# A change to a kernel

A Trainium2 kernel in raw Bass. Each change is traced through the code before it is run; then its result is given, and at the end why.

## The inputs

From the reference program:

~~~python
D_MODEL = 1024
BATCH = 1
SEQ = 128
DEPTH = 4
DEC_BATCH = 1
DEC_SEQ = 128
PAST_LEN = 128
GRID_W = 64
N_MIXERS = 3
N_POOL_LAYERS = (DEPTH + 2) // 3
N_ATTN_LAYERS = (DEPTH + 1) // 3
N_FOURIER_LAYERS = DEPTH // 3
POOL_WINDOWS = (2, 4, 8, 16)
POOL_GROUPS = 4
POOL_CH = D_MODEL // POOL_GROUPS
HEAD_DIM = 64
N_HEADS = D_MODEL // HEAD_DIM
WIN_ROWS = 8
WIN_COLS = 16
FOURIER_GROUPS = 4
N_EXPERTS = 16
N_EXPERT_GROUPS = 4
EXPERTS_PER_GROUP = N_EXPERTS // N_EXPERT_GROUPS
TOP_K = 2
D_EXPERT = 512
EPS = 1e-6
ATTN_SCALE = HEAD_DIM ** -0.5
kernel_name = 'hybrid_pool_natten_fourier_moe_dit_step'
_drawn_inputs = setup_inputs
def setup_inputs(seed: int = 0) -> dict:
    key = jax.random.key(seed)
    kk = jax.random.split(key, 24)
    D = D_MODEL
    def nrm(k, shape, s):
        return jax.random.normal(k, shape, jnp.float32) * s
    return {
        'x_prompt': nrm(kk[0], (BATCH, SEQ, D), 1.0),
        'x_sample': nrm(kk[1], (DEC_BATCH, DEC_SEQ, D), 1.0),
        'cache_k': nrm(kk[2], (DEC_BATCH, N_ATTN_LAYERS, PAST_LEN, N_HEADS, HEAD_DIM), 1.0),
        'cache_v': nrm(kk[3], (DEC_BATCH, N_ATTN_LAYERS, PAST_LEN, N_HEADS, HEAD_DIM), 1.0),
        'c': nrm(kk[4], (DEC_BATCH, D), 1.0),
        'c_ctx': nrm(kk[5], (D,), 1.0),
        'ada_w': nrm(kk[6], (DEPTH, D, 6 * D), 0.5 * D ** -0.5),
        'ada_b': nrm(kk[7], (DEPTH, 6 * D), 0.01),
        'norm1_g': 1.0 + nrm(kk[8], (DEPTH, D), 0.1),
        'norm2_g': 1.0 + nrm(kk[9], (DEPTH, D), 0.1),
        'pool_w': nrm(kk[10], (N_POOL_LAYERS, POOL_GROUPS, POOL_CH, POOL_CH), POOL_CH ** -0.5),
        'pool_scale': 1.0 + nrm(kk[11], (N_POOL_LAYERS, D), 0.1),
        'attn_wqkv': nrm(kk[12], (N_ATTN_LAYERS, D, 3 * D), D ** -0.5),
        'attn_wo': nrm(kk[13], (N_ATTN_LAYERS, D, D), D ** -0.5),
        'attn_rpb': nrm(kk[14], (N_ATTN_LAYERS, N_HEADS, 2 * WIN_ROWS - 1, 2 * WIN_COLS - 1), 0.1),
        'fourier_w': nrm(kk[15], (N_FOURIER_LAYERS, D, D), D ** -0.5),
        'router_w': nrm(kk[16], (D, N_EXPERTS), D ** -0.5),
        'router_b': nrm(kk[17], (N_EXPERTS,), 0.01),
        'moe_w_gate': nrm(kk[18], (DEPTH, N_EXPERTS, D, D_EXPERT), D ** -0.5),
        'moe_w_up': nrm(kk[19], (DEPTH, N_EXPERTS, D, D_EXPERT), D ** -0.5),
        'moe_w_down': nrm(kk[20], (DEPTH, N_EXPERTS, D_EXPERT, D), D_EXPERT ** -0.5),
        'final_norm_g': 1.0 + nrm(kk[21], (D,), 0.1),
    }
def setup_inputs(seed=0):
    import zlib
    import numpy as np
    out = dict(_drawn_inputs(seed))
    spreads = {}
    factors = {}
    for name, (base, spread) in spreads.items():
        noise = np.random.default_rng([zlib.crc32(name.encode()), seed]).standard_normal(out[name].shape)
        drawn = base * np.exp(spread * noise) if base else spread * noise
        out[name] = __import__('jax').numpy.asarray(drawn.astype(out[name].dtype))
    for name, factor in factors.items():
        out[name] = (out[name] * factor).astype(out[name].dtype)
    return out
~~~

## The kernel

This version passes the check below. Parts that the changes do not touch are left out, as marked.

~~~python
from contextlib import ExitStack
import numpy as np
import concourse.bass as bass
from concourse import mybir
F32 = mybir.dt.float32
F32R = mybir.dt.float32r
I32 = mybir.dt.int32
ALU = mybir.AluOpType
ACT = mybir.ActivationFunctionType
AX_X = mybir.AxisListType.X
P = 128
D = 1024
DB = D // P
SEQ = 128
NSEQ = 2
T = NSEQ * SEQ
DEPTH = 4
HEADS = 16
HD = 64
PAIRS = HEADS // 2
E = 16
GROUP = 4
# ... lines 23 to 34 left out
NU = len(UNITS)
# ... lines 36 to 55 left out
PE_ONEHOT_TURN, PE_GATES = 12, 13
ONEHOT_COPIED, GATES_COPIED = 16, 15
NEXT_ONEHOT = 24
PE_GATHER = {NU - 7: [0], NU - 6: [1], NU - 5: [2, 3], NU - 4: [4], NU - 3: [5], NU - 2: [6], NU - 1: [7]}
# ... lines 60 to 65 stand in the diff
ADA_PER = ADA_CHUNKS // NG
ADA_SLOTS = 2
PE_ADA = {7: 0, 15: 1, 22: 2, 28: 3, 34: 4, 40: 5}
PE_ADA_TURN = {11: 0, 18: 1, 25: 2, 31: 3, 37: 4, 43: 5}
# ... lines 70 to 79 left out
def host_constants():
# ... lines 81 to 85 left out
    base[:, C_HALVES:C_HALVES + SLOTS] = (i[:, None] % SLOTS) == np.arange(SLOTS)[None, :]
    base[:, C_IOTA:C_IOTA + P] = (i % SLOTS)[None, :]
    base[:, C_LIMITS:C_LIMITS + 3] = SLOTS * np.arange(1, 4)[None, :]
    j = np.arange(GROUP)
    base[:, C_BEFORE:C_BEFORE + 16] = (j[None, :] < j[:, None]).reshape(1, 16)
    base[:, C_AFTER:C_AFTER + 16] = (j[None, :] > j[:, None]).reshape(1, 16)
    pool = np.zeros((P, 4, P), np.float32)
# ... lines 93 to 99 stand in the diff
    ok = (cq[None, :] >= start[:, None]) & (cq[None, :] < start[:, None] + WIN_COLS)
    attn[:, 0, :] = np.where(ok, 0.0, MASKED)
    attn[i, 1, (i // GRID_W) * GRID_W + GRID_W - 1 - cq] = 1.0
    four = np.zeros((P, 2 * P + 2 * 512), np.float32)
    wn = 2 * np.pi * np.outer(i, i) / SEQ
    four[:, 0:P] = np.cos(wn) / np.sqrt(SEQ)
    four[:, P:2 * P] = -np.sin(wn) / np.sqrt(SEQ)
    c = np.arange(256)
    wc = 2 * np.pi * np.outer(c, c) / 256
    both = np.concatenate([np.cos(wc), np.sin(wc)], axis=1) / 16.0
    four[:, 2 * P:] = both.reshape(2, P, 512).transpose(1, 0, 2).reshape(P, 1024)
    return {"k_base": base, "k_pool": pool.reshape(P, 512), "k_attn": attn.reshape(P, 256), "k_four": four}
def build(nc, x_prompt, x_sample, cache_k, cache_v, c, c_ctx, ada_w, ada_b, norm1_g, norm2_g, pool_w,
# ... lines 113 to 116 left out
    with ctx:
        def sb(name, shape, dt=F32, stack=ctx):
            return stack.enter_context(nc.sbuf_tensor(name, shape, dt))
        def sem(name):
            return ctx.enter_context(nc.semaphore(name))
        xT = sb("xT", [P, DB, T])
        hT = sb("hT", [P, DB, T])
# ... lines 124 to 133 left out
        amul = sb("amul", [P, DB, NSEQ])
        pcoef = sb("pcoef", [P, DB, NSEQ])
        ms = sb("ms", [P, T])
        rstd = sb("rstd", [P, T])
        newton = sb("newton", [P, T])
# ... lines 139 to 148 left out
        before = const[:, C_BEFORE:C_BEFORE + 16]
        after = const[:, C_AFTER:C_AFTER + 16]
# ... lines 151 to 169 left out
        with ExitStack() as mix:
# ... lines 171 to 176 left out
            ckT = sb("ckT", [P, DB, SEQ], F32, mix)
            knew = sb("knew", [P, D], F32, mix)
            bias = sb("bias", [P, HEADS, P], F32, mix)
            oT = sb("oT", [P, DB, T], F32, mix)
            soft = sb("soft", [P, 2, 2, 3 * P], F32, mix)
            pT = sb("pT", [P, 2, 2, 3 * P], F32, mix)
            kattn = sb("kattn", [P, 2, P], F32, mix)
            mstat = sb("mstat", [P, 2, 3, 4], F32, mix)
            rpad = sb("rpad", [HEADS, 3, P], F32, mix)
# ... lines 186 to 194 stand in the diff
            sb("work3", [P, DB, T], F32, mix3)
            sb("wm3", [P, WM_RING, DB, WM_COLS], F32, mix3)
            ftok = sb("ftok", [P, NSEQ, 4, 512], F32, mix3)
            fT = sb("fT", [P, DB, T], F32, mix3)
            kfour = sb("kfour", [P, 2 * P + 1024], F32, mix3)
        with ExitStack() as mix4:
            sb("work4", [P, DB, T], F32, mix4)
# ... lines 202 to 220 left out
        ps = ctx.enter_context(nc.psum_tensor("ps", [P, 8, 512], F32))
        B_G, B_U, B_Y, B_T, B_A, B_M = 0, 1, 2, 4, 5, 7
        bias_dram = nc.dram_tensor("bias_rows", [HEADS, 3, P], F32, kind="Internal").ap()
# ... lines 224 to 228 left out
        s_xq = sem("s_xq")
        s_sq = sem("s_sq")
        s_ss = sem("s_ss")
        s_ms = sem("s_ms")
        s_rt = sem("s_rt")
        s_n1 = sem("s_n1")
        s_n2 = sem("s_n2")
        s_hq = sem("s_hq")
# ... lines 237 to 252 left out
        s_ga = sem("s_ga")
        s_gev = sem("s_gev")
        s_god = sem("s_god")
# ... lines 256 to 270 left out
        s_ada = sem("s_ada")
        s_adac = sem("s_adac")
        s_adat = sem("s_adat")
# ... lines 274 to 281 stand in the diff
        s_qkve = sem("s_qkve")
        s_qkvo = sem("s_qkvo")
        s_bias = sem("s_bias")
        s_pad = sem("s_pad")
        s_flip = sem("s_flip")
        s_biass = sem("s_biass")
# ... lines 288 to 306 left out
        KINDS = [l % 3 for l in range(DEPTH)]
# ... lines 308 to 310 left out
        KC_AFTER = [32, 80, 96, 128]
        def quarter(t, q):
            return t[:, 2 * q:2 * q + 2, :]
        def per_token(v, q):
            return v[:, 2 * q:2 * q + 2, :].unsqueeze(3).to_broadcast([P, 2, NSEQ, SEQ])
        def by_seq(t):
            return t.rearrange("p d (s t) -> p d s t", s=NSEQ)
# ... lines 318 to 321 left out
        def _(sp):
# ... lines 323 to 326 left out
            def load_units(l, e, q):
                kind, _, i = UNITS[2 * q]
                slot = q % RAW
                if kind == "gu":
                    rows = slice(i * P, (i + 2) * P)
                    for n, w in enumerate((moe_w_gate, moe_w_up)):
                        sp.dma_start(raw[:, slot, :, n * F:(n + 1) * F],
                                     w[l, e, rows, :].rearrange("(b p) f -> p b f", p=P)).then_inc(s_raw[slot], 16)
# ... lines 335 to 343 left out
            for l in range(DEPTH):
                def group(k):
                    it = base + k
# ... lines 347 to 353 left out
                    for q in range(PAIR_LOADS):
                        if q in ADA_LOADED:
                            ada_chunk(ADA_LOADED[q])
                        sp.wait_ge(s_lo, it * NU + 2 * q + 2)
# ... lines 358 to 372 left out
        def _(pool):
# ... lines 374 to 393 left out
            for dst, src in loads:
                pool.dma_start(dst, src).then_inc(s_load, 16)
            def weight_tile(name, i):
# ... lines 397 to 399 left out
                src = {"qkv": attn_wqkv, "wo": attn_wo, "four": fourier_w}[name][0]
                pool.dma_start(wm[:, n % WM_RING, :, :],
                               src.rearrange("(b p) n -> p b n", p=P)[:, :, i * WM_COLS:(i + 1) * WM_COLS]
                               ).then_inc(s_wm[n % WM_RING], 16)
            for l in range(DEPTH):
                pool.wait_ge(s_xq, 4 * (2 * l) + 4)
                if KINDS[l] == 0:
                    j = l // 3
                    if l == 0:
# ... lines 409 to 416 stand in the diff
                    pool.dma_start(kattn[:, :, :], k_attn).then_inc(s_kc, 16)
                    pool.dma_start(ck[:, :], cache_k[0, 0].rearrange("m h d -> m (h d)")).then_inc(s_kc, 16)
                    pool.dma_start(cv[:, :], cache_v[0, 0].rearrange("m h d -> m (h d)")).then_inc(s_kc, 16)
                    nc.gpsimd.memset(rpad[:, :, :], 0.0).then_inc(s_pad, 1)
                    pool.wait_ge(s_pad, 1)
                    pool.dma_start(rpad[:, :, 48:79], attn_rpb[0, :, WIN_ROWS - 2:WIN_ROWS + 1, :]).then_inc(s_bias, 16)
                    pool.wait_ge(s_bias, 16)
                    pool.dma_start(bias_dram, rpad[:, :, :]).then_inc(s_bias, 16)
                    pool.wait_ge(s_bias, 32)
                    for r in range(2):
                        for kr in range(2):
                            src = bass.AP(tensor=bias_dram.tensor, offset=(kr - r + 1) * P,
# ... lines 429 to 431 left out
                            pool.dma_start(dst, src).then_inc(s_bias, 16)
# ... lines 433 to 442 left out
                else:
                    pool.dma_start(kfour[:, :], k_four).then_inc(s_kc, 16)
# ... lines 445 to 447 left out
                nc.gpsimd.memset(hT[:, :, :], 0.0).then_inc(s_acc0, 1)
# ... lines 449 to 452 left out
        def _(ac):
            ac.wait_ge(s_vecs, 1)
            nc.scalar.activation(cact[:, :, :], cond.rearrange("p (s b) -> p s b", s=NSEQ), ACT.Silu).then_inc(s_cact, 1)
            def ada_copy(count):
                ac.wait_ge(s_ada, count + 1)
                ac.wait_ge(s_adat, count - (ADA_CHUNKS - 6))
                nc.scalar.activation(ada_row[0:NSEQ, :], ps[0:NSEQ, B_M, T:T + ADA_COLS], ACT.Copy).then_inc(s_adac, 1)
            def copy_first(a, b):
                for chunk in range(a * MOD_CHUNKS, b * MOD_CHUNKS):
                    ac.wait_ge(s_ada, chunk + 1)
                    nc.scalar.activation(ada_rows[:, chunk * ADA_COLS:(chunk + 1) * ADA_COLS],
                                         ps[0:NSEQ, B_M, T:T + ADA_COLS], ACT.Copy).then_inc(s_adac, 1)
            def norm(n):
                for q in range(4):
                    ac.wait_ge(s_xq, 4 * n + q + 1)
                    if n == 0 and q == 0:
                        ac.wait_ge(s_xt, 4)
                    nc.scalar.activation(quarter(work, q), quarter(xT, q), ACT.Square).then_inc(s_sq, 1)
                ac.wait_ge(s_ms, n + 1)
                nc.scalar.activation(rstd[:, :], ms[:, :], ACT.Sqrt).then_inc(s_rt, 1)
            def router(l):
# ... lines 474 to 478 left out
                for b in range(4):
                    ac.wait_ge(s_tok, 4 * l + b + 1)
                    nc.scalar.activation(h_hi[:, b // 2, (b % 2) * 512:(b % 2 + 1) * 512], ps[:, b, :],
                                         ACT.Copy).then_inc(s_thi, 1)
            def mixer_attention():
                for t in range(0, 12, 2):
                    ac.wait_ge(s_wmu, t + 1)
                    bank = ps[:, t % 4, :]
                    if t < 8:
                        dst = quarter(work if t < 4 else kT, t % 4)
                        nc.scalar.activation(dst, bank.rearrange("p (d t) -> p d t", d=2), ACT.Copy).then_inc(s_qkve, 1)
                    else:
                        nc.scalar.activation(vtok[:, :, (t - 8) * 256:(t - 7) * 256],
                                             bank.rearrange("p (s n) -> p s n", s=NSEQ), ACT.Copy).then_inc(s_qkve, 1)
                for b in range(4):
# ... lines 494 to 496 left out
                    nc.scalar.activation(dst, ps[:, 4 + b, :], ACT.Copy).then_inc(s_kts, 1)
                def exps(hp):
                    ac.wait_ge(s_max, hp + 1)
                    for e in range(2):
                        for part, (a, b) in enumerate(((0, P), (P, 3 * P))):
                            v = soft[:, hp % 2, e, a:b]
                            nc.scalar.activation(v, v, ACT.Exp, bias=mstat[:, hp % 2, 1, 2 * e + part:2 * e + part + 1],
                                                 accum_out=mstat[:, hp % 2, 2, 2 * e + part:2 * e + part + 1]
                                                 ).then_inc(s_exp, 1)
                def copy_turned(hp):
                    ac.wait_ge(s_pt2, hp + 1)
                    if hp >= 2:
# ... lines 509 to 518 stand in the diff
                    nc.scalar.activation(ftok[:, b // 4, b % 4, :], ps[:, b, :], ACT.Copy).then_inc(s_f1e, 1)
                for g in range(4):
                    ac.wait_ge(s_f2, g + 1)
                    nc.scalar.activation(quarter(fT, g), ps[:, g, :].rearrange("p (d t) -> p d t", d=2),
                                         ACT.Copy).then_inc(s_f2s, 1)
            base = 0
# ... lines 525 to 531 stand in the diff
                    mixer_fourier()
                norm(2 * l + 1)
                if l == 0:
                    copy_first(4, 5)
# ... lines 536 to 549 stand in the diff
                            ac.wait_ge(s_gcs, it + 1)
                        if e % 2 == 0:
                            ac.wait_ge(s_comb, it8 + (4 * l + 4 + 2 * e))
                    for b in range(2):
                        nc.scalar.activation(y_hi[:, e % 2, b * 512:(b + 1) * 512], ps[:, B_Y + b, :], ACT.Copy,
# ... lines 555 to 561 stand in the diff
                    it = ac.snap(base + k)
                    it8 = ac.snap(it * 8)
                    it48 = ac.snap(it * NU)
                    gi = ac.snap(it + l)
                    following = ac.snap(it + (l + 1))
                    def split_hi(u):
                        slot = (u // 2) % RAW
                        if u % 2 == 0:
                            ac.wait_ge(s_raw[slot], it * (32 * PAIR_LOADS // RAW) + 32 * (u // 2 // RAW + 1))
                        ac.wait_ge(s_unit, it48 + (u + 1))
                        nc.scalar.activation(w_hi[:, u % RING, :], raw[:, slot, u % 2, :], ACT.Copy).then_inc(s_hi, 1)
                    for u in range(NU):
                        split_hi(u)
                        if u in GU_COPIED:
                            e = GU_COPIED[u]
                            ac.wait_ge(s_unit, it48 + (RING + END_GU[e] + 1))
                            ac.wait_ge(s_turn, it * GROUP + e + GRANT)
                            for b in range(2):
                                nc.scalar.activation(gu[:, b * F:(b + 1) * F], ps[:, B_G + b, :], ACT.Copy).then_inc(s_gus, 1)
                        if u == ONEHOT_COPIED:
                            for b in range(2):
                                ac.wait_ge(s_oht, it * 2 + (b + 1))
                                nc.scalar.activation(onehotT[:, 2 * b:2 * b + 2, :], ps[:, B_A + b, :].rearrange(
                                    "p (e t) -> p e t", e=2), ACT.Copy).then_inc(s_ohs, 1)
                        if u in SILU:
                            e = SILU[u]
                            ac.wait_ge(s_turn, it * GROUP + (e + 1) + GRANT)
# ... lines 589 to 595 stand in the diff
                            output_hi(OUTPUT_HI[u], it48, it8, it)
                        if u in GATHERED_EVEN:
                            gathered(following, GATHERED_EVEN[u])
                        if u in ADA_COPIED and l < DEPTH - 1:
                            ada_copy(it * ADA_PER + (ADA_CHUNKS + ADA_COPIED[u]))
                base = ac.snap(base + n * NG)
                gathered(base + l, DB - 2)
                output_hi(3, base * NU, None, None)
            norm(2 * DEPTH)
            for b in range(4):
                ac.wait_ge(s_yt, b + 1)
                nc.scalar.activation(xio[:, b // 2, (b % 2) * 512:(b % 2 + 1) * 512], ps[:, b, :], ACT.Copy).then_inc(s_yts, 1)
        @block.vector
        def _(v):
            links = [0]
            def link(ins):
                links[0] += 1
                ins.then_inc(s_link, 1)
                v.wait_ge(s_link, links[0])
# ... lines 615 to 618 left out
            for q in range(4):
                v.wait_ge(s_xt, q + 1)
                v.tensor_copy(quarter(xT, q), ps[:, q, :].rearrange("p (d t) -> p d t", d=2)).then_inc(s_xq, 1)
            v.wait_ge(s_vecs, 2)
            def store_ada(layer, chunk, count):
# ... lines 624 to 626 left out
                v.tensor_tensor(m.rearrange("p (n s) -> p n s", s=NSEQ),
                                ps[:, B_M, 0:2 * ADA_NB].rearrange("p (n s) -> p n s", s=NSEQ),
                                bb.unsqueeze(2).to_broadcast([P, ADA_NB, NSEQ]), ALU.add).then_inc(s_adas, 1)
            def store_first(a, b):
                for n in range(a, b):
                    v.wait_ge(s_adat, n + 1)
                    v.tensor_tensor(mod(0, n), ps[:, MOD_BANK[n], 0:2 * DB].rearrange("p (n s) -> p n s", s=NSEQ),
                                    adab[:, n * DB:(n + 1) * DB].unsqueeze(2).to_broadcast([P, DB, NSEQ]),
                                    ALU.add).then_inc(s_adas, 1)
                v.wait_ge(s_adas, b)
# ... lines 637 to 665 stand in the diff
                        v.wait_ge(s_n2, 4 * n + q + 1)
                        v.tensor_tensor(h, h, per_token(shift, q), ALU.add).then_inc(s_hq, 1)
            def residual(src, coef, q):
                for d in range(2):
                    for s in range(NSEQ):
                        x = xT[:, 2 * q + d, s * SEQ:(s + 1) * SEQ]
                        ins = v.scalar_tensor_tensor(x, src(d, s), coef[:, 2 * q + d, s:s + 1], x, ALU.mult, ALU.add)
                ins.then_inc(s_xq, 1)
            def residual_from_banks(done, before, coef, first_bank):
                for q in range(4):
                    v.wait_ge(done, before + q + 1)
                    bank = ps[:, first_bank + q, :]
# ... lines 678 to 716 stand in the diff
                    if t < 8:
                        dst = quarter(work if t < 4 else kT, t % 4)
                        v.tensor_copy(dst, bank.rearrange("p (d t) -> p d t", d=2)).then_inc(s_qkvo, 1)
# ... lines 720 to 725 stand in the diff
                    if hp >= 2:
                        v.wait_ge(s_pt2, hp - 1)
                    else:
                        v.wait_ge(s_biass, 4)
                    banks = ps[:, 2 * par:2 * par + 2, 0:3 * P]
                    v.tensor_scalar(soft[:, par, :, 0:P], banks[:, :, 0:P], SCALE, None, ALU.mult)
                    v.tensor_scalar(soft[:, par, :, 2 * P:3 * P], banks[:, :, 2 * P:3 * P], SCALE, None, ALU.mult)
                    link(v.scalar_tensor_tensor(soft[:, par, :, P:2 * P], banks[:, :, P:2 * P], SCALE,
                                                bias[:, 2 * hp:2 * hp + 2, :], ALU.mult, ALU.add))
                    v.tensor_reduce(mstat[:, par, 0, 0:4:2], soft[:, par, :, 0:P], AX_X, ALU.max)
                    link(v.tensor_reduce(mstat[:, par, 0, 1:4:2], soft[:, par, :, P:3 * P], AX_X, ALU.max))
                    v.tensor_scalar(mstat[:, par, 1, :], mstat[:, par, 0, :], -1.0, None, ALU.mult).then_inc(s_max, 1)
                def normalise(hp):
                    par = hp % 2
                    v.wait_ge(s_exp, 4 * hp + 4)
                    link(v.reciprocal(mstat[:, par, 0, :], mstat[:, par, 2, :]))
                    for part, (a, b) in enumerate(((0, P), (P, 3 * P))):
                        r = mstat[:, par, 0, part:4:2].unsqueeze(2).to_broadcast([P, 2, b - a])
                        ins = v.tensor_tensor(soft[:, par, :, a:b], soft[:, par, :, a:b], r, ALU.mult)
                    ins.then_inc(s_prob, 1)
                def copy_output(hp):
# ... lines 747 to 758 stand in the diff
                for b in range(1, 8, 2):
                    v.wait_ge(s_f1, b + 1)
                    v.tensor_copy(ftok[:, b // 4, b % 4, :], ps[:, b, :]).then_inc(s_f1o, 1)
                residual_from_banks(s_wmu, WM_AT[("four", 0)], mod(l, 2), 0)
            def router(l):
                v.wait_ge(s_sig, l + 1)
                sc = r_sc[:, :, :]
                link(v.tensor_tensor(r_sel[:, :, :].rearrange("p (s g) e -> p s (g e)", s=NSEQ), sc,
# ... lines 767 to 769 left out
                for i in range(3):
                    m = 3 - i
                    ins = v.tensor_tensor(r_pair[:, :, at:at + m], sel[:, :, i:i + 1].to_broadcast([P, NSEQ * NG, m]),
# ... lines 773 to 793 left out
                mask = r_mask[:, :, :]
                v.tensor_tensor(mask.rearrange("p s (g e) -> p (s g) e", e=GROUP), r_rank[:, :, :],
                                best.unsqueeze(2).to_broadcast([P, NSEQ * NG, GROUP]), ALU.mult).then_inc(s_mask, 1)
# ... lines 797 to 803 left out
                for b in range(4):
                    v.wait_ge(s_thi, 4 * l + b + 1)
                    piece = (slice(None), b // 2, slice((b % 2) * 512, (b % 2 + 1) * 512))
                    v.tensor_tensor(h_lo[piece], ps[:, b, :], h_hi[piece].bitcast(F32), ALU.subtract).then_inc(s_tlo, 1)
# ... lines 808 to 819 left out
                v.tensor_scalar(rounds[:, l:l + 1], r_cnt[:, 4:5], 1.0, None, ALU.add).then_inc(s_rounds, 1)
                v.wait_ge(s_rounds, l + 1)
            base = 0
            for l in range(DEPTH):
# ... lines 824 to 829 left out
                def onehots(group, g):
                    pos = posx[:, :, :, :].rearrange("p k s e -> p (k s e)")[:, bass.ds(group * 8, 8)]
                    v.tensor_tensor(onehot[:, :, :, :].rearrange("p s e c -> p (s e) c"),
                                    iota.unsqueeze(1).to_broadcast([P, 8, P]),
# ... lines 834 to 843 stand in the diff
                        piece = (slice(None), e % 2, slice(b * 512, (b + 1) * 512))
                        v.scalar_tensor_tensor(y_lo[piece], ps[:, B_Y + b, :], gcol[:, e:e + 1],
                                               y_hi[piece].bitcast(F32), ALU.mult, ALU.subtract).then_inc(s_ylo, 1)
                def add_up(q, count):
                    v.wait_ge(s_comb, count)
                    h = quarter(hT, q)
                    v.tensor_tensor(h, h, ps[:, B_A + q % 2, :].rearrange("p (d t) -> p d t", d=2),
                                    ALU.add).then_inc(s_acc, 1)
                v.wait_ge(s_posx, 2)
# ... lines 853 to 859 stand in the diff
                    it = v.snap(base + k)
                    it8 = v.snap(it * 8)
                    it48 = v.snap(it * NU)
# ... lines 863 to 865 left out
                    gi = v.snap(it + l)
                    following = v.snap(it + (l + 1))
                    def split_lo(u):
                        v.wait_ge(s_hi, it48 + (u + 1))
                        v.tensor_tensor(w_lo[:, u % RING, :], raw[:, (u // 2) % RAW, u % 2, :],
                                        w_hi[:, u % RING, :].bitcast(F32), ALU.subtract).then_inc(s_lo, 1)
                    for u in range(NU):
# ... lines 873 to 875 left out
                        if u == GATES_COPIED:
                            v.wait_ge(s_gc, it + 1)
                            v.tensor_copy(gcol[:, :], ps[:, B_Y, 0:GROUP]).then_inc(s_gcs, 1)
                        if u in HIDDEN:
                            e = HIDDEN[u]
                            v.wait_ge(s_silu, it * GROUP + (e + 1))
                            v.tensor_tensor(act[:, :], sg[:, :], ps[:, B_T, FB * SLOTS:2 * FB * SLOTS],
                                            ALU.mult).then_inc(s_prod, 1)
                            v.wait_ge(s_prod, it * GROUP + (e + 1) + GRANT)
                            v.wait_ge(s_unit, it48 + (RING + (END_DN[e - 1] + 1 if e else 0)))
                            a3 = act[:, :].rearrange("p (b s) -> p b s", b=FB)
                            v.tensor_copy(a_hl[:, :, 0:SLOTS], a3).then_inc(s_ahi, 1)
                            v.wait_ge(s_ahi, it * GROUP + (e + 1))
                            v.tensor_tensor(a_hl[:, :, SLOTS:2 * SLOTS], a3, a_hl[:, :, 0:SLOTS].bitcast(F32),
                                            ALU.subtract).then_inc(s_alo, 1)
# ... lines 891 to 916 left out
        def _(pe):
# ... lines 918 to 958 left out
            def router(l):
                n = 2 * l + 1
                for s in range(NSEQ):
                    for b in range(DB):
                        if s == 0 and b % 2 == 0:
                            pe.wait_ge(s_hq, 4 * n + b // 2 + 1)
# ... lines 965 to 967 left out
                for b in range(4):
                    s, half = b // 2, b % 2
# ... lines 970 to 981 left out
                pe.matmul(ps[:, B_M, 2 * E:3 * E], ones, r_mask[:, 1, :], start=False, stop=True).then_inc(s_pos, 1)
            def mixer_pool(l):
                if l == 0:
# ... lines 985 to 1005 stand in the diff
                        pe.wait_ge(s_hq, 4 * (2 * l) + 4)
                    pe.wait_ge(s_wm[n % WM_RING], 16 * (n // WM_RING + 1))
                    if t >= 4:
# ... lines 1009 to 1012 left out
                    for d in range(2):
                        for b in range(DB):
                            if t < 8:
                                lhs, rhs = wm[:, n % WM_RING, b, d * P:(d + 1) * P], hT[:, b, :]
                            else:
# ... lines 1018 to 1023 stand in the diff
                        j = 4 * (b % 2) + i
                        src = ck[:, j * P:(j + 1) * P] if b < 2 else kT[:, j, 0:SEQ]
                        if b == 2 and i == 0:
                            pe.wait_ge(s_qkve, 4)
                            pe.wait_ge(s_qkvo, 4)
                        mm = pe.transpose(ps[:, 4 + b, i * P:(i + 1) * P], src, ident)
# ... lines 1030 to 1033 left out
                def scores(hp):
                    if hp >= 2:
                        pe.wait_ge(s_max, hp - 1)
                    for e in range(2):
                        rows = slice(e * HD, (e + 1) * HD)
                        bank = ps[:, 2 * (hp % 2) + e, :]
# ... lines 1040 to 1071 left out
                pe.wait_ge(s_os, PAIRS)
# ... lines 1073 to 1082 left out
            def mixer_fourier(l):
                pe.wait_ge(s_kc, KC_AFTER[l])
                chan = kfour[:, 2 * P:].rearrange("p (b n) -> p b n", b=2)
                for b8 in range(8):
                    s, g = b8 // 4, b8 % 4
                    pe.wait_ge(s_hq, 4 * (2 * l) + g + 1)
# ... lines 1089 to 1105 left out
            for l in range(DEPTH):
# ... lines 1107 to 1112 left out
                (mixer_pool, mixer_attention, mixer_fourier)[KINDS[l]](l)
# ... lines 1114 to 1116 left out
                    pe.wait_ge(s_adac, 4 * MOD_CHUNKS)
                norm(2 * l + 1)
                pe.wait_ge(s_ms, 2 * l + 2)
                if l == 0:
# ... lines 1121 to 1132 stand in the diff
                def combine(pair, q):
                    for d in range(2):
                        n2 = 0
                        for e in range(2):
                            for y in (y_hi, y_lo):
                                mm = pe.matmul(ps[:, B_A + q % 2, d * T:(d + 1) * T],
# ... lines 1139 to 1142 left out
                def combine_last(q, it8, gi):
                    if q == 0:
                        pe.wait_ge(s_ylo, it8 + (2 * l + 2 + GRANT))
                    if q < 2:
                        pe.wait_ge(s_god if q else s_gev, gi * 4 + 4)
                    else:
                        pe.wait_ge(s_acc, it8 + (4 * l + q - 1 + GRANT))
                    combine(1, q)
                pe.wait_ge(s_rounds, l + 1)
                pe.wait_ge(s_tlo, 4 * l + 4)
# ... lines 1153 to 1159 stand in the diff
                    it = pe.snap(base + k)
                    it4 = pe.snap(it * 4)
                    it8 = pe.snap(it * 8)
                    it48 = pe.snap(it * NU)
                    gi = pe.snap(it + l)
                    following = pe.snap(it + (l + 1))
                    def gate_up_unit(e, b):
                        u = FIRST[("gu", e)] + b
                        if e == 0:
                            pe.wait_ge(s_god if b % 2 else s_gev, gi * 4 + (b // 2 + 1))
                        if b == 0:
                            pe.wait_ge(s_gus, it8 + 2 * e + GRANT)
                        pe.wait_ge(s_lo, it48 + (u + 1 + RAW_CREDIT))
# ... lines 1173 to 1177 left out
                    def down_unit(e, b):
                        u = FIRST[("dn", e)] + b
                        if b == 0:
                            pe.wait_ge(s_alo, it4 + (e + 1))
                            pe.wait_ge(s_ylo, it8 + (2 * l + 2 + 2 * e + GRANT))
                            if e == 0:
                                pe.wait_ge(s_gcs, it + 1)
                        pe.wait_ge(s_lo, it48 + (u + 1 + RAW_CREDIT))
# ... lines 1186 to 1190 left out
                    def turn(e):
                        pe.wait_ge(s_gus, it8 + (2 * e + 2) + GRANT)
# ... lines 1193 to 1197 left out
                    def turn_onehots():
                        pe.wait_ge(s_acc, it8 + (4 * l + 4 + GRANT))
# ... lines 1200 to 1249 left out
            for b in range(4):
                s, half = b // 2, b % 2
# ... lines 1252 to 1279 left out
~~~

## The check

Each version is built for the chip and then run in the instruction-level simulator with its race detector on. The run must end, and the outputs must be finite and agree with the reference within bounds. A version can fail by a data race, a semaphore race, a deadlock, NaN or inf, wrong values, a read of memory that it has not written, or a refusal by the build. The simulator fills memory that was never written with NaN and refuses most reads of bytes that still belong to an earlier tile. The race detector takes semaphore waits and drains, with what follows from them, as order. Queue order serves between TensorE's matmuls and transposes, except in the row-tile case below; on another engine it does not order a compute instruction's write after an earlier compute instruction's read, whatever the distance. It also counts as data races, when nothing orders them, two engines on one PSUM bank and 32-partition quadrant, reads included; two matmuls from different row tiles of one tiling mode into one bank and quadrant; and two Pool instructions in which different Q7 cores both read or both write the same 16 partitions, the cores being counted from each operand's start partition. A wait on an engine's compute instruction covers its earlier compute instructions. Most reads of SBUF or PSUM bytes last written under another tensor's name are refused, padding included.

## Change 1, to the kernel above

~~~diff
--- before.py
+++ after.py
@@ -60,6 +60,7 @@
 GATHERED_EVEN = {NU - 4: 0, NU - 2: 2, NU - 1: 4}
 GATHERED_ODD = {NU - 4: 1, NU - 2: 3, NU - 1: 5}
 LAST_EVEN, LAST_ODD = 1, 0
+FIRST_GATHER_BANKS = [2, 3, 5, 6, 4, 7, 5, 6]
 ADA_COLS = 256
 ADA_NB = ADA_COLS // P
 ADA_CHUNKS = 6 * D // ADA_COLS
@@ -93,7 +94,8 @@
     for g, win in enumerate((2, 4, 8, 16)):
         lo = np.clip(i - win // 2, 0, SEQ)
         hi = np.clip(i - win // 2 + win, 0, SEQ)
-        pool[:, g, :] = (1.0 / (hi - lo))[None, :]
+        inside = (i[:, None] >= lo[None, :]) & (i[:, None] < hi[None, :])
+        pool[:, g, :] = inside / (hi - lo)[None, :] - np.eye(P)
     attn = np.zeros((P, 2, P), np.float32)
     cq = i % GRID_W
     start = np.clip(cq - WIN_COLS // 2, 0, GRID_W - WIN_COLS)
@@ -186,9 +188,7 @@
         with ExitStack() as mix2:
             work2 = sb("work2", [P, DB, T], F32, mix2)
             ada_rows = sb("ada_rows", [NSEQ, 6 * D], F32, mix2)
-            zpad = sb("zpad", [P, DB, NSEQ, 144], F32, mix2)
-            wsum = sb("wsum", [P, DB, NSEQ, 144], F32, mix2)
-            poolT = sb("poolT", [P, DB, T], F32, mix2)
+            ztok = sb("ztok", [P, 4, NSEQ, 256], F32, mix2)
             kpool = sb("kpool", [P, 4, P], F32, mix2)
             wp = sb("wp", [P, 4, 2, 256], F32, mix2)
         with ExitStack() as mix3:
@@ -274,8 +274,9 @@
         s_posx = sem("s_posx")
         s_adas = sem("s_adas")
         s_kc = sem("s_kc")
-        s_pz = sem("s_pz")
-        s_pt = sem("s_pt")
+        s_z = sem("s_z")
+        s_ze = sem("s_ze")
+        s_zo = sem("s_zo")
         s_mix = sem("s_mix")
         s_wm = [sem(f"s_wm{k}") for k in range(WM_RING)]
         s_wmu = sem("s_wmu")
@@ -409,8 +410,6 @@
                         pool.wait_ge(s_vecs, 2)
                     pool.dma_start(kpool[:, :, :], k_pool).then_inc(s_kc, 16)
                     pool.dma_start(wp[:, :, :, :], pool_w[j].rearrange("g (b p) d -> p g b d", p=P)).then_inc(s_kc, 16)
-                    nc.gpsimd.memset(zpad[:, :, :, 0:8], 0.0).then_inc(s_pz, 1)
-                    nc.gpsimd.memset(zpad[:, :, :, 136:144], 0.0).then_inc(s_pz, 1)
                 elif KINDS[l] == 1:
                     for i in range(3):
                         weight_tile("qkv", i)
@@ -509,10 +508,17 @@
                         ac.wait_ge(s_o, hp - 1)
                     nc.scalar.activation(pT[:, hp % 2, :, :], ps[:, 4:6, 0:3 * P], ACT.Copy).then_inc(s_pts, 1)
                 exps(0)
+                exps(1)
                 for hp in range(PAIRS):
-                    if hp + 1 < PAIRS:
-                        exps(hp + 1)
                     copy_turned(hp)
+                    if hp + 2 < PAIRS:
+                        exps(hp + 2)
+            def mixer_pool(l):
+                j = l // 3
+                for g in range(0, 4, 2):
+                    ac.wait_ge(s_z, 4 * j + g + 1)
+                    nc.scalar.activation(ztok[:, g, :, :].rearrange("p s n -> p (s n)"), ps[:, g, :],
+                                         ACT.Copy).then_inc(s_ze, 1)
             def mixer_fourier():
                 for b in range(0, 8, 2):
                     ac.wait_ge(s_f1, b + 1)
@@ -525,7 +531,11 @@
             for l in range(DEPTH):
                 norm(2 * l)
                 if l == 0:
-                    copy_first(0, 4)
+                    copy_first(0, 3)
+                if KINDS[l] == 0:
+                    mixer_pool(l)
+                if l == 0:
+                    copy_first(3, 4)
                 if KINDS[l] == 1:
                     mixer_attention()
                 if KINDS[l] == 2:
@@ -536,14 +546,17 @@
                 router(l)
                 if l == 0:
                     copy_first(5, 6)
-                def gathered(gi, db):
+                def gathered(gi, db, bank=None):
                     ac.wait_ge(s_ga, gi * 8 + (db + 1))
                     nc.scalar.activation(
                         xg[:, db, :, :].rearrange("p e (h s) -> p h e s", h=2),
-                        ps[:, B_A, :].rearrange("p (h e s) -> p h e s", h=2, e=GROUP), ACT.Copy).then_inc(s_gev, 1)
-                def output_hi(e, it48, it8, it):
+                        ps[:, B_A if bank is None else bank, :].rearrange("p (h e s) -> p h e s", h=2, e=GROUP),
+                        ACT.Copy).then_inc(s_gev, 1)
+                def output_hi(e, it48, it8, it, gi=None):
                     if e == 3:
                         ac.wait_ge(s_unit, it48 + RING)
+                        if it is not None:
+                            ac.wait_ge(s_god, gi * 4 + 1)
                     else:
                         ac.wait_ge(s_unit, it48 + (RING + END_DN[e] + 1))
                         if e == 0:
@@ -555,7 +568,7 @@
                                              scale=gcol[:, e:e + 1]).then_inc(s_yhi, 1)
                 first = ac.snap(base + l)
                 for db in range(0, DB - 2, 2):
-                    gathered(first, db)
+                    gathered(first, db, FIRST_GATHER_BANKS[db])
                 ac.wait_ge(s_rounds, l + 1)
                 n = ac.value_load(rounds[0:1, l:l + 1], min_val=1, max_val=MAX_ROUNDS)
                 with ac.Fori(0, n * NG) as k:
@@ -589,7 +602,7 @@
                             ac.wait_ge(s_prod, it * GROUP + e + GRANT)
                             nc.scalar.activation(sg[:, :], ps[:, B_T, 0:FB * SLOTS], ACT.Silu).then_inc(s_silu, 1)
                         if u == LAST_HI:
-                            output_hi(3, it48, it8, it)
+                            output_hi(3, it48, it8, it, gi)
                         if u == LAST_EVEN:
                             gathered(gi, DB - 2)
                         if u in OUTPUT_HI:
@@ -637,29 +650,42 @@
             v.memset(posx[:, MAX_ROUNDS * NG, :, :], -1.0).then_inc(s_posx, 1)
             v.memset(ada_row[:, :], 0.0).then_inc(s_posx, 1)
             def norm(n, gain, scale, shift, stores=None):
+                g2 = gain.unsqueeze(2).to_broadcast([P, DB, NSEQ])
+                def gain_and_scale():
+                    if scale is None:
+                        link(v.tensor_copy(amul[:, :, :], g2))
+                    else:
+                        link(v.scalar_tensor_tensor(amul[:, :, :], scale, 1.0, g2, ALU.add, ALU.mult))
+                def times_gain(q, src, done):
+                    v.tensor_tensor(by_seq(quarter(hT, q)), by_seq(quarter(src, q)), per_token(amul, q),
+                                    ALU.mult).then_inc(done, 1)
+                def times_rstd(q, src, done):
+                    v.tensor_tensor(quarter(hT, q), quarter(src, q), rstd[:, :].unsqueeze(1).to_broadcast([P, 2, T]),
+                                    ALU.mult).then_inc(done, 1)
+                if stores is None:
+                    gain_and_scale()
+                    for q in range(4):
+                        v.wait_ge(s_xq, 4 * n + q + 1)
+                        times_gain(q, xT, s_n1)
                 v.wait_ge(s_ss, n + 1)
                 v.tensor_scalar(ms[:, :], ps[:, B_M, 0:T], 1.0 / D, EPS, ALU.mult, ALU.add).then_inc(s_ms, 1)
                 v.wait_ge(s_rt, n + 1)
                 link(v.reciprocal(rstd[:, :], rstd[:, :]))
-                link(v.tensor_tensor(newton[:, :], rstd[:, :], rstd[:, :], ALU.mult))
+                link(v.scalar_tensor_tensor(newton[:, :], rstd[:, :], -0.5, rstd[:, :], ALU.mult, ALU.mult))
                 link(v.tensor_tensor(newton[:, :], newton[:, :], ms[:, :], ALU.mult))
-                link(v.tensor_scalar(newton[:, :], newton[:, :], -0.5, 1.5, ALU.mult, ALU.add))
-                link(v.tensor_tensor(rstd[:, :], rstd[:, :], newton[:, :], ALU.mult))
-                r2 = rstd[:, :].unsqueeze(1).to_broadcast([P, 2, T])
-                for q in range(4):
-                    v.tensor_tensor(quarter(hT, q), quarter(xT, q), r2, ALU.mult).then_inc(s_n1, 1)
+                link(v.scalar_tensor_tensor(rstd[:, :], newton[:, :], 1.5, rstd[:, :], ALU.add, ALU.mult))
                 if stores is not None:
+                    for q in range(4):
+                        times_rstd(q, xT, s_n1)
                     store_first(*stores)
-                g2 = gain.unsqueeze(2).to_broadcast([P, DB, NSEQ])
-                if scale is None:
-                    link(v.tensor_copy(amul[:, :, :], g2))
-                else:
-                    link(v.scalar_tensor_tensor(amul[:, :, :], scale, 1.0, g2, ALU.add, ALU.mult))
+                    gain_and_scale()
                 last = s_hq if shift is None else s_n2
                 for q in range(4):
-                    h = by_seq(quarter(hT, q))
                     v.wait_ge(s_n1, 4 * n + q + 1)
-                    v.tensor_tensor(h, h, per_token(amul, q), ALU.mult).then_inc(last, 1)
+                    if stores is None:
+                        times_rstd(q, hT, last)
+                    else:
+                        times_gain(q, hT, last)
                 if shift is not None:
                     for q in range(4):
                         h = by_seq(quarter(hT, q))
@@ -678,39 +704,15 @@
                     residual(lambda d, s: bank[:, (2 * d + s) * SEQ:(2 * d + s + 1) * SEQ], coef, q)
             def mixer_pool(l):
                 j = l // 3
-                v.wait_ge(s_pz, 2 * j + 2)
-                for q in range(4):
-                    v.wait_ge(s_hq, 4 * (2 * l) + q + 1)
-                    link(v.tensor_copy(zpad[:, 2 * q:2 * q + 2, :, 8:136], by_seq(quarter(hT, q))))
-                v.wait_ge(s_kc, KC_AFTER[l])
-                link(v.tensor_tensor(wsum[:, :, :, 0:143], zpad[:, :, :, 0:143], zpad[:, :, :, 1:144], ALU.add))
-                width, n = 2, 143
-                sums, spare = wsum, zpad
-                for g in range(4):
-                    out = by_seq(quarter(poolT, g))
-                    a = 8 - width // 2
-                    inv = kpool[:, g, :].unsqueeze(1).unsqueeze(1).to_broadcast([P, 2, NSEQ, SEQ])
-                    link(v.tensor_tensor(out, sums[:, 2 * g:2 * g + 2, :, a:a + SEQ], inv, ALU.mult))
-                    v.tensor_tensor(out, out, by_seq(quarter(hT, g)), ALU.subtract).then_inc(s_pt, 1)
-                    if g < 3:
-                        n -= width
-                        rest = slice(2 * g + 2, DB)
-                        link(v.tensor_tensor(spare[:, rest, :, 0:n], sums[:, rest, :, 0:n],
-                                             sums[:, rest, :, width:width + n], ALU.add))
-                        sums, spare = spare, sums
-                        width *= 2
+                for g in range(1, 4, 2):
+                    v.wait_ge(s_z, 4 * j + g + 1)
+                    v.tensor_copy(ztok[:, g, :, :].rearrange("p s n -> p (s n)"), ps[:, g, :]).then_inc(s_zo, 1)
                 if l == 0:
                     store_first(2, 3)
                 gain = pscale[:, j * DB:(j + 1) * DB].unsqueeze(2).to_broadcast([P, DB, NSEQ])
                 link(v.tensor_tensor(pcoef[:, :, :], mod(l, 2), gain, ALU.mult))
                 residual_from_banks(s_mix, 4 * j, pcoef, 0)
             def mixer_attention(l):
-                v.wait_ge(s_kc, KC_AFTER[l])
-                mask = kattn[:, 0, :].unsqueeze(1).to_broadcast([P, 4, P])
-                for b in range(4):
-                    v.wait_ge(s_flip, b + 1)
-                    v.tensor_tensor(bias[:, 4 * b:4 * b + 4, :], ps[:, 4 + b, :].rearrange("p (h k) -> p h k", h=4),
-                                    mask, ALU.add).then_inc(s_biass, 1)
                 for t in range(1, 12, 2):
                     v.wait_ge(s_wmu, t + 1)
                     bank = ps[:, t % 4, :]
@@ -720,6 +722,12 @@
                     else:
                         v.tensor_copy(vtok[:, :, (t - 8) * 256:(t - 7) * 256],
                                       bank.rearrange("p (s n) -> p s n", s=NSEQ)).then_inc(s_qkvo, 1)
+                v.wait_ge(s_kc, KC_AFTER[l])
+                mask = kattn[:, 0, :].unsqueeze(1).to_broadcast([P, 4, P])
+                for b in range(4):
+                    v.wait_ge(s_flip, b + 1)
+                    v.tensor_tensor(bias[:, 4 * b:4 * b + 4, :], ps[:, 4 + b, :].rearrange("p (h k) -> p h k", h=4),
+                                    mask, ALU.add).then_inc(s_biass, 1)
                 def scale_bias_max(hp):
                     par = hp % 2
                     v.wait_ge(s_sc, hp + 1)
@@ -747,12 +755,13 @@
                     v.wait_ge(s_o, hp + 1)
                     v.tensor_copy(oT[:, hp, :], ps[:, 6 + hp % 2, 0:T]).then_inc(s_os, 1)
                 scale_bias_max(0)
+                scale_bias_max(1)
                 for hp in range(PAIRS):
-                    if hp + 1 < PAIRS:
-                        scale_bias_max(hp + 1)
                     normalise(hp)
                     if hp >= 1:
                         copy_output(hp - 1)
+                    if hp + 2 < PAIRS:
+                        scale_bias_max(hp + 2)
                 copy_output(PAIRS - 1)
                 residual_from_banks(s_wmu, WM_AT[("wo", 0)], mod(l, 2), 0)
             def mixer_fourier(l):
@@ -834,10 +843,11 @@
                                     pos.unsqueeze(2).to_broadcast([P, 8, P]), ALU.is_equal).then_inc(s_oh, 1)
                     v.tensor_copy(gsel[:, :, :].rearrange("p s e -> p (s e)"),
                                   gx[:, :, :, :].rearrange("p g s e -> p (g s e)")[:, bass.ds(g * 8, 8)]).then_inc(s_oh, 1)
-                def gathered(gi, db):
+                def gathered(gi, db, bank=None):
                     v.wait_ge(s_ga, gi * 8 + (db + 1))
                     v.tensor_copy(xg[:, db, :, :].rearrange("p e (h s) -> p h e s", h=2),
-                                  ps[:, B_A + 1, :].rearrange("p (h e s) -> p h e s", h=2, e=GROUP)).then_inc(s_god, 1)
+                                  ps[:, B_A + 1 if bank is None else bank, :].rearrange(
+                                      "p (h e s) -> p h e s", h=2, e=GROUP)).then_inc(s_god, 1)
                 def output_lo(e, count):
                     for b in range(2):
                         v.wait_ge(s_yhi, count + (b + 1))
@@ -853,7 +863,7 @@
                 onehots(0, 0)
                 first = v.snap(base + l)
                 for db in range(1, DB - 2, 2):
-                    gathered(first, db)
+                    gathered(first, db, FIRST_GATHER_BANKS[db])
                 n = v.value_load(rounds[0:1, l:l + 1], min_val=1, max_val=MAX_ROUNDS)
                 v.wait_ge(s_acc0, 4 * (l + 1))
                 with v.Fori(0, n * NG) as k:
@@ -985,21 +995,22 @@
                     pe.wait_ge(s_ms, 1)
                     ada_first(0, 3)
                 pe.wait_ge(s_kc, KC_AFTER[l])
+                j = l // 3
                 for g in range(4):
-                    pe.wait_ge(s_pt, 4 * (l // 3) + g + 1)
+                    pe.wait_ge(s_hq, 4 * (2 * l) + g + 1)
+                    for s in range(NSEQ):
+                        for b in range(2):
+                            mm = pe.matmul(ps[:, g, s * T:(s + 1) * T], hT[:, 2 * g + b, s * SEQ:(s + 1) * SEQ],
+                                           wp[:, g, b, :], start=(b == 0), stop=(b == 1))
+                    mm.then_inc(s_z, 1)
+                for g in range(4):
+                    pe.wait_ge(s_zo if g % 2 else s_ze, 2 * j + g // 2 + 1)
                     for d in range(2):
-                        for b in range(2):
-                            mm = pe.matmul(ps[:, g, d * T:(d + 1) * T], wp[:, g, b, d * P:(d + 1) * P],
-                                           poolT[:, 2 * g + b, :], start=(b == 0), stop=(b == 1))
+                        for s in range(NSEQ):
+                            mm = pe.matmul(ps[:, g, (2 * d + s) * SEQ:(2 * d + s + 1) * SEQ],
+                                           ztok[:, g, s, d * P:(d + 1) * P], kpool[:, g, :], start=True, stop=True)
                     mm.then_inc(s_mix, 1)
             def mixer_attention(l):
-                pe.wait_ge(s_kc, KC_AFTER[l])
-                pe.wait_ge(s_ms, 2 * l + 1)
-                pe.wait_ge(s_bias, 16 * 6)
-                rows = oT[:, :, :].rearrange("p d t -> p (d t)")
-                for b in range(4):
-                    pe.matmul(ps[:, 4 + b, :], kattn[:, 1, :], rows[:, b * 512:(b + 1) * 512],
-                              start=True, stop=True).then_inc(s_flip, 1)
                 for t in range(12):
                     n = WM_AT[("qkv", t)]
                     if t == 0:
@@ -1018,6 +1029,13 @@
                                 lhs, rhs = hT[:, b, d * SEQ:(d + 1) * SEQ], wm[:, n % WM_RING, b, :]
                             mm = pe.matmul(ps[:, t % 4, d * T:(d + 1) * T], lhs, rhs, start=(b == 0), stop=(b == DB - 1))
                     mm.then_inc(s_wmu, 1)
+                pe.wait_ge(s_kc, KC_AFTER[l])
+                pe.wait_ge(s_ms, 2 * l + 1)
+                pe.wait_ge(s_bias, 16 * 6)
+                rows = oT[:, :, :].rearrange("p d t -> p (d t)")
+                for b in range(4):
+                    pe.matmul(ps[:, 4 + b, :], kattn[:, 1, :], rows[:, b * 512:(b + 1) * 512],
+                              start=True, stop=True).then_inc(s_flip, 1)
                 pe.wait_ge(s_biass, 4)
                 for b in range(4):
                     for i in range(4):
@@ -1121,12 +1139,14 @@
                     ada_first(4, 5)
                     pe.wait_ge(s_adac, 5 * MOD_CHUNKS)
                 router(l)
-                def gather(gi, db):
-                    if db >= 2:
+                def gather(gi, db, bank=None):
+                    if bank is None and db >= 2:
                         pe.wait_ge(s_god if db % 2 else s_gev, gi * 4 + db // 2)
+                    elif db >= 6:
+                        pe.wait_ge(s_god if db % 2 else s_gev, gi * 4 + (db - 4) // 2 + 1)
                     for half, h in enumerate((h_hi, h_lo)):
                         for s in range(NSEQ):
-                            mm = pe.matmul(ps[:, B_A + db % 2, half * 256:(half + 1) * 256],
+                            mm = pe.matmul(ps[:, B_A + db % 2 if bank is None else bank, half * 256:(half + 1) * 256],
                                            h[:, s, db * P:(db + 1) * P], onehot[:, s, :, 0:SLOTS],
                                            start=(s == 0), stop=(s == NSEQ - 1))
                     mm.then_inc(s_ga, 1)
@@ -1153,7 +1173,7 @@
                 first = pe.snap(base + l)
                 pe.wait_ge(s_oh, first * 2 + 2)
                 for db in range(DB):
-                    gather(first, db)
+                    gather(first, db, FIRST_GATHER_BANKS[db])
                 n = pe.value_load(rounds[0:1, l:l + 1], min_val=1, max_val=MAX_ROUNDS)
                 pe.wait_ge(s_acc0, 4 * (l + 1))
                 with pe.Fori(0, n * NG) as k:
~~~

### Trace

1. Hunks in order.
- New list `FIRST_GATHER_BANKS`; `k_pool` becomes a [token, token] matrix.
- `zpad`, `wsum`, `poolT` go, `ztok` [P,4,2,256] comes; `kpool` and `wp` move lower in `mix2`.
- `s_pz`, `s_pt` become `s_z`, `s_ze`, `s_zo`; the Pool memsets go.
- ACT: `exps` runs two ahead; new `mixer_pool`; `copy_first(0, 4)` is split.
- ACT: `gathered` takes a bank; `output_hi(3)` waits on `s_god`.
- DVE: `norm` multiplies by the gain before the statistics; Newton is fused.
- DVE: `mixer_pool` is two copies; the bias additions follow the qkv copies; `scale_bias_max` runs two ahead; `gathered` takes a bank.
- PE: pool as two matmul stages; flips after qkv; the first gathers use banks 2,3,5,6,4,7,5,6.

2. Pool algebra. Stage one has lhsT `hT[:, 2g+b, s*SEQ:...]` (channel × token) and rhs `wp[:, g, b, :]`, giving token × 256, summed over b. Stage two has lhsT `ztok[:, g, s, d*P:...]` and rhs `kpool[:, g, :]`, giving channel × token in column block `2d+s`. The matrix column for t holds 1/(hi-lo) inside the window, minus the identity. Averaging tokens commutes with the channel product, so the result is the old (mean − h)·W. `residual_from_banks` reads block `2*d+s`, which matches.

3. Does the second accumulation in a bank spoil the first? s=0 is finished before s=1 starts with `start=(b == 0)`. By the Trainium skill's PSUM page, `first_mm` clears bits and not data, and no later matmul adds to s=0. Stage two is all single matmuls. Closed.

4. Pool counts. ACT waits `s_z >= 4j+1` and `4j+3`, and DVE `4j+2` and `4j+4`. PE waits `s_ze >= 2j+1` (g=0), `s_zo >= 2j+1` (g=1), then 2j+2 for g=2,3. With j=1: 3,3,4,4 after two increments each in layer 0. Bank g is rewritten only after its own copy, and that copy writes the `ztok[g]` stage two reads. `wp` and `kpool` follow `s_kc`.

5. Does the ACT split deadlock layer 0? PE runs `ada_first(0, 3)` and then stage one; ACT runs `copy_first(0, 3)`, the z copies, then `copy_first(3, 4)`. PE's wait for `4 * MOD_CHUNKS` comes after the mixer. PE's call for vector 3 is in left-out lines; the printed mixer asks only for 0 to 2. No cycle shows.

6. Moved bytes. `kpool` and `wp` now lie over parts of the old `zpad` and `wsum`. Their DMAs still follow `s_xq` and, for l=0, `s_vecs >= 2`. At l=3 `s_xq >= 28` follows the last MoE residual, and ACT's trailing `gathered` precedes its `output_hi(3)`, on which that residual depends. `ztok` is written after `s_z`, hence after `s_hq`. Neighbours declared in left-out lines stay unseen.

7. `norm` writes `hT` early. Is a reader still active? For odd n each `s_xq` follows a residual that waited on `s_mix` or `s_wmu`, and those PE instructions are later than PE's reads of `hT`. For even n the wait `s_xq >= 4n+q+1` is on the DVE residual that ends quarter q, so it covers a same-engine read of it. `times_rstd` in place waits `s_n1`.

8. `gain_and_scale` now comes before any `link` of its norm. Is `mod` visible? The fresh modulations of layer 0 take the `stores` path, which still ends with `v.wait_ge(s_adas, b)` first. For later layers `store_ada` ran within the expert loop; the tail is left out, but a residual reading `hT` after `add_up` needs a wait on `s_acc`, which covers earlier DVE instructions. The previous readers of `amul` were covered by the `s_n2` or `s_n1` waits. Fused Newton: (−0.5·r·r·ms + 1.5)·r, unchanged in value. ACT's next `rstd` write follows `s_ms`, which DVE issues after `s_n2` covered the rstd products.

9. Attention, flips late. Qkv uses banks 0 to 3, flips 4 to 7; PE keeps its `s_ms` wait for bank 7 and its `s_bias` wait. The DVE odd qkv copies need nothing from the flips, and `s_wmu` 12 precedes them. `s_biass` now also covers the qkv copies. Weight DMAs do not wait for a flip. Closed.

10. Two ahead. `scale_bias_max(2)` waits `s_pt2 >= 1`, so `soft[0]` has been turned; its `link` orders the `mstat` rewrite after `normalise(0)`. ACT: `exps(0)`, `exps(1)`, `copy_turned(0)`, `exps(2)`. DVE: `normalise(0)`, `scale_bias_max(2)`, `normalise(1)`, `copy_output(0)`, `scale_bias_max(3)`. Can PE block? `scores(2)` needs `s_max >= 1`, already met; at a middle hp=4 `scale_bias_max(6)` needs `scores(6)`, whose `s_max >= 5` is met. Output hp reuses the bank of hp−2, whose copy was one DVE trip earlier. The PE loop itself is left out; with one score step ahead of the turn no cycle forms. At hp=6,7 no new scale is issued.

11. First gathers. db 0 to 5 have six distinct banks. db=6 (bank 5) waits `s_gev >= gi*4+2`, meaning db 0 and 2 are copied; db 2 used bank 5. db=7 (bank 6) waits `s_god >= gi*4+2`, meaning db 3. The loop's `gathered(gi, DB - 2)` reads default bank 5, and the odd partner bank 6: they match.

12. Are banks 2,3,4,7 free? The router's tokens in 2 and 3 end with `s_tlo`, which PE waits on. Router reads of bank 7 by DVE precede `onehots(0, 0)`, whose second `s_oh` PE awaits. In the loop, `gate_up_unit(0, b)` waits for every gather copy: b=4 covers bank 4, b=5 bank 7, before `PE_ADA` at u=7 or a turn.

13. At `LAST_HI` on a layer's first trip ACT reads banks 2 and 3 while DVE may still copy db 1 from bank 3. That would be a bank conflict. The added `ac.wait_ge(s_god, gi * 4 + 1)` puts the DVE copy first; bank 2 was copied by ACT itself, and DVE's low part waits `s_yhi`. The value read is a placeholder; bank 2/3 previously held finite tokens and now holds finite gathers, so its cancellation does not rest on the bank being zero. On later trips db 1 of this gi was copied in the previous trip. After the loop `it` is None, so `gi=None` is never multiplied.

14. Forecast: no fault follows from the printed lines. The riskiest new access is ACT's read of bank 3 on the first trip, closed by the `s_god` wait. Residual risk lies in left-out overlays and the PE attention loop. A pass is expected.

Verdict before the run: it passes the check (chance of passing: 83 in 100).

### Result

The version passed the check.

## Why change 1 passed

A near version failed with a data race:

~~~text
PsumBankConflict: PSUM bank conflict (core 0): PE WRITE(ps) and the earlier Activation READ(ps) both use PSUM bank 5, partitions 0-31, and nothing orders them: the earlier instruction is Activation instruction #44 and engine PE is only synchronized with Activation instructions through #42.
Prior Instruction I-2756 : ACT Activation wait:S[s_ga]>=3 out=[dt.float32r@xg_set+1024:[[4096, 128], [64, 2], [128, 4], [1, 64]]] in=[dt.float32@ps_set+2560:[[4096, 128], [1, 512]], 0, 1, 0] func=ActivationFunctionType.Copy  update:S[s_gev]++1
[cut]
~~~

From that version to this one:

~~~diff
--- before.py
+++ after.py
@@ -1144,5 +1144,5 @@
                         pe.wait_ge(s_god if db % 2 else s_gev, gi * 4 + db // 2)
                     elif db >= 6:
-                        pe.wait_ge(s_god if db % 2 == 0 else s_gev, gi * 4 + (db - 4))
+                        pe.wait_ge(s_god if db % 2 else s_gev, gi * 4 + (db - 4) // 2 + 1)
                     for half, h in enumerate((h_hi, h_lo)):
                         for s in range(NSEQ):
~~~

The first eight gathers per layer now take `FIRST_GATHER_BANKS = [2, 3, 5, 6, 4, 7, 5, 6]`. Six banks are distinct; db=6 reuses bank 5 from db=2, and db=7 reuses bank 6 from db=3. ACT copies the even db and raises `s_gev`; DVE copies the odd ones and raises `s_god`. The safe wait is therefore on the same parity's semaphore, at the second copy: `pe.wait_ge(s_god if db % 2 else s_gev, gi * 4 + (db - 4) // 2 + 1)`, which gives `gi * 4 + 2` for both.

The near version had `s_god if db % 2 == 0 else s_gev`. There db=6 waited on DVE's count of 2, which says nothing about ACT's copy of db=2. The message shows this reader: an Activation instruction waiting `S[s_ga]>=3` (gi 0, db=2), raising `s_gev`, reading `ps_set+2560` (bank 5). PE was synchronised with ACT only through #42, while the read is #44. The PE writer is cut from the message; db=6 is the likely one. db=7 waited on ACT's count of 3, but DVE's read of bank 6 was still ordered: PE had already waited at db=6 for `s_god` at `gi * 4 + 2`, which covers DVE's copy of db=3.

The deciding rule, that two engines on one bank and quadrant need an order, stands in the message and on the Trainium skill's PSUM page, which makes it a hardware error.

The trace in hindsight. The forecast was right. Step 11 decided it: db=6 needs `s_gev >= gi*4+2` and db=7 needs `s_god >= gi*4+2`, the very line that the near version had wrong. Step 13 closed the other bank risk, bank 3 at `LAST_HI`, with `gi * 4 + 1`.



Steps 5, 6, 8, 10 and 12 lean partly on left-out lines: vector 3's PE call, neighbouring overlays, the `store_ada` tail, the PE attention loop and the unit order. Step 9's "Weight DMAs do not wait for a flip" passes over left-out lines of `weight_tile`, and step 13's remark on cancellation has no printed support. The pass settles these doubts for the simulator only.

To carry over. When gathers that shared two PSUM banks are spread over a bank list, check for each reused bank that the writer waits on the semaphore of the engine that copied its previous content, at the count of that copy.
